# A change to a kernel

A Trainium2 kernel in Tile for eight cores. Each change is traced through the code before it is run; then its result is given, and at the end why.

## The inputs

From the reference program:

~~~python
D_MODEL = 2048
BATCH = 1
SEQ = 512
DEPTH = 2
NORM_EPS = 1e-6
BLOCK = 128
LRU_WIDTH = 1024
LRU_BLOCKS = 8
LRU_BLOCK_DIM = LRU_WIDTH // LRU_BLOCKS
CONV_WIDTH = 4
LRU_C = 8.0
SWA_Q_HEADS = 16
SWA_KV_HEADS = 2
SWA_HEAD_DIM = 64
SWA_GROUP = SWA_Q_HEADS // SWA_KV_HEADS
SWA_WIDTH = SWA_Q_HEADS * SWA_HEAD_DIM
SWA_KV_WIDTH = SWA_KV_HEADS * SWA_HEAD_DIM
WINDOW = 128
EVEN_SPLITS = [LRU_WIDTH, LRU_WIDTH, SWA_WIDTH, SWA_KV_WIDTH, SWA_KV_WIDTH, SWA_WIDTH]
EVEN_IN = sum(EVEN_SPLITS)
EVEN_MIX = LRU_WIDTH + SWA_WIDTH
MLA_HEADS = 8
MLA_Q_RANK = 768
MLA_KV_RANK = 512
MLA_NOPE = 128
MLA_ROPE = 64
MLA_V = 128
MLA_WIDTH = MLA_HEADS * MLA_V
ROPE_THETA = 10000.0
DIFF_HEADS = 8
DIFF_QK = 64
DIFF_V = 2 * DIFF_QK
DIFF_QK_WIDTH = DIFF_HEADS * 2 * DIFF_QK
DIFF_WIDTH = DIFF_HEADS * DIFF_V
DIFF_LAYER_IDX = 1
DIFF_LAMBDA_INIT = 0.8 - 0.6 * math.exp(-0.3 * DIFF_LAYER_IDX)
ODD_IN = sum(ODD_SPLITS)
ODD_MIX = MLA_WIDTH + DIFF_WIDTH
~~~

The reference program's inputs, by name, type and shape, before any split over the cores:

~~~text
x: bfloat16 [1, 512, 2048]
norm_gains: bfloat16 [2, 2048]
final_norm_gain: bfloat16 [2048]
l0_w_in: bfloat16 [2048, 4352]
l0_conv_w: bfloat16 [4, 1024]
l0_conv_b: bfloat16 [1024]
l0_gate_x_w: bfloat16 [8, 128, 128]
l0_gate_x_b: bfloat16 [8, 128]
l0_gate_a_w: bfloat16 [8, 128, 128]
l0_gate_a_b: bfloat16 [8, 128]
l0_lru_lambda: bfloat16 [1024]
l0_sinks: bfloat16 [16]
l0_w_out: bfloat16 [2048, 2048]
l1_w_in: bfloat16 [2048, 6464]
l1_q_norm: bfloat16 [768]
l1_w_uq: bfloat16 [768, 1536]
l1_kv_norm: bfloat16 [512]
l1_w_ukv: bfloat16 [512, 2048]
l1_lambda_q1: bfloat16 [64]
l1_lambda_k1: bfloat16 [64]
l1_lambda_q2: bfloat16 [64]
l1_lambda_k2: bfloat16 [64]
l1_subln: bfloat16 [128]
l1_w_out: bfloat16 [2048, 2048]
~~~

## The kernel

This version passes the check below. Parts that the changes do not touch are left out, as marked.

~~~python
import math
import ml_dtypes
import numpy as np
import concourse.bass as bass
from concourse import mybir
from concourse.replica_groups import get_cc_xor_peer_info
AL = mybir.AluOpType
AF = mybir.ActivationFunctionType
AX = mybir.AxisListType
BF = mybir.dt.bfloat16
F16 = mybir.dt.float16
F32 = mybir.dt.float32
I32 = mybir.dt.int32
ALLC = ("core_a", "core_b", "hbm")
LAMBDA_INIT = 0.8 - 0.6 * math.exp(-0.3)
NEG = -1e9
def input_shard_spec():
    return {
        "final_norm_gain": (ALLC,),
        "l0_conv_w": (None, ALLC),
        "l0_conv_b": (ALLC,),
        "l0_gate_x_w": (ALLC, None, None),
# ... lines 23 to 34 left out
def _consts():
# ... lines 36 to 45 left out
    csq = np.concatenate([cos, cos, -sin, sin], 0).astype(np.float32)
    tk = np.zeros((96, 1024), np.float32)
    sel = np.zeros((96, 258), np.float32)
    for r in range(8):
# ... lines 50 to 61 left out
        sel[12 * r + 10, 257] = sel[12 * r + 11, 257] = 1.0
    return cb, csq, tk, sel.astype(np.float16)
def kernel(tc, ins, outs):
    nc = tc.nc
# ... lines 66 to 74 left out
    with tc.sbuf_pool(name="sb", bufs=1) as sb, tc.psum_pool(name="ps", bufs=1) as ps:
        def TB(shape, dt, name):
            return sb.tile(shape, dt, name=name)
        p0c = tc.sbuf_pool(name="p0", bufs=1)
        p0 = p0c.__enter__()
        def T0(shape, dt, name):
            return p0.tile(shape, dt, name=name)
        def PA(name, dt=F32):
            return ps.tile([128, 512], dt, name=name, tag="A", bufs=4)
        def PS(name, dt=F32):
            return ps.tile([128, 512 if dt == F32 else 1024], dt, name=name, tag="S", bufs=2)
        def PT(name, dt=F32):
            return ps.tile([128, 512 if dt == F32 else 1024], dt, name=name, tag="T", bufs=2)
        x_d = ins["x"][0].rearrange("(t p) d -> p t d", p=128)
        w0 = ins["l0_w_in"][:].rearrange("(k p) c -> p k c", p=128)
        w1 = ins["l1_w_in"][:].rearrange("(k p) c -> p k c", p=128)
        prm = TB([32, 128], BF, "prm")
        nc.vector.memset(prm[:], 0.0)
        lamc = TB([128, 1], BF, "lamc")
        nc.scalar.dma_start(lamc[:], ins["l0_lru_lambda"][:, None])
        cb = TB([128, 384], BF, "cb")
        nc.scalar.dma_start(cb[:], cb_d[:])
        nc.scalar.dma_start(prm[0:16, :], ins["norm_gains"][0].rearrange("(r c) -> r c", c=128))
        identb = cb[:, 0:128]
        xn = T0([128, 4, 2048], BF, "xn")
        wx = T0([128, 16, 128], BF, "wx")
        wq = T0([128, 16, 128], BF, "wq")
        wkv = T0([128, 16, 128], BF, "wkv")
        def ldx(j):
            nc.sync.dma_start(xn[:, :, 256 * j:256 * j + 256], x_d[:, :, 256 * j:256 * j + 256])
        for j in range(4):
            ldx(j)
        nc.sync.dma_start(wx[:, 0:8, :], w0[:, 0:8, bass.ds(pid * 128, 128)])
# ... lines 108 to 112 left out
        nc.sync.dma_start(wq[:], w0[:, :, bass.ds(pid * 128 + 2048, 128)])
        nc.gpsimd.dma_start(prm[16:20, :], ins["l0_conv_w"][:])
        nc.gpsimd.dma_start(prm[20:21, :], ins["l0_conv_b"][None, :])
        nc.gpsimd.dma_start(prm[21:22, :], ins["l0_gate_x_b"][:])
        nc.gpsimd.dma_start(prm[22:23, :], ins["l0_gate_a_b"][:])
        nc.gpsimd.dma_start(prm[24:25, :], ins["l1_subln"][None, :])
        wgx = TB([128, 128], BF, "wgx")
        wga = TB([128, 128], BF, "wga")
        nc.gpsimd.dma_start(wgx[:], ins["l0_gate_x_w"][0])
        nc.gpsimd.dma_start(wga[:], ins["l0_gate_a_w"][0])
        rows = TB([1, 1024], BF, "rows")
        nc.gpsimd.dma_start(rows[0:1, 160:162], ins["l0_sinks"][None, :])
        wlg = T0([128, 16, 128], BF, "wlg")
        nc.sync.dma_start(wlg[:], w0[:, :, bass.ds(pid * 128 + 1024, 128)])
        wsg = T0([128, 16, 128], BF, "wsg")
        nc.sync.dma_start(wsg[:], w0[:, :, bass.ds(pid * 128 + 3328, 128)])
        nc.sync.dma_start(rows[0:1, 0:96], ins["l1_q_norm"][None, :])
        nc.sync.dma_start(rows[0:1, 96:160], ins["l1_kv_norm"][None, :])
        nc.sync.dma_start(rows[0:1, 256:512], ins["final_norm_gain"][None, :])
        for i, n in enumerate(("l1_lambda_q1", "l1_lambda_k1", "l1_lambda_q2", "l1_lambda_k2")):
            nc.sync.dma_start(rows[0:1, 512 + 64 * i:576 + 64 * i], ins[n][None, :])
        xo = T0([128, 4, 256], BF, "xo")
        nc.sync.dma_start(xo[:], x_d[:, :, bass.ds(pid * 256, 256)])
        g1r = TB([2, 128], BF, "g1r")
        nc.sync.dma_start(g1r[:], ins["norm_gains"][1].rearrange("(r c) -> r c", c=128)[bass.ds(pid * 2, 2), :])
        wo0 = T0([128, 16, 256], BF, "wo0")
        nc.sync.dma_start(wo0[:], ins["l0_w_out"][:].rearrange("(k p) c -> p k c", p=128))
        wlat = TB([128, 16, 168], BF, "wlat")
        nc.sync.dma_start(wlat[:, :, 0:96], w1[:, :, bass.ds(pid * 96, 96)])
        nc.sync.dma_start(wlat[:, :, 96:160], w1[:, :, bass.ds(pid * 64 + 768, 64)])
        nc.sync.dma_start(wlat[:, :, 160:168], w1[:, :, bass.ds(pid * 8 + 1280, 8)])
        wl1 = {n: sb.tile([128, 16, 128], BF, name="w_" + n) for n in ("dq", "dk", "dv", "mg", "dg")}
        wl1_off = {"dq": 2368, "dk": 3392, "dv": 4416, "mg": 1344, "dg": 5440}
        wuq = TB([128, 6, 256], BF, "wuq")
        wukv = TB([128, 4, 256], BF, "wukv")
        wo1 = TB([128, 16, 256], BF, "wo1")
        sel = TB([96, 258], F16, "sel")
        def gated(dst, src, after):
            if after is not None:
                idx = tuple([slice(0, 1)] + [0] * (len(dst.shape) - 2) + [slice(0, 1)])
                nc.gpsimd.tensor_copy(dst[idx], after)
            nc.sync.dma_start(dst, src)
        def load_w1(n, after):
            gated(wl1[n][:], w1[:, :, bass.ds(pid * 128 + wl1_off[n], 128)], after)
        load_w1("dq", None)
        load_w1("dk", None)
        ya_all = TB([128, 8, 512], F16, "ya_all")
        yb_all = TB([128, 8, 512], F16, "yb_all")
# ... lines 161 to 164 left out
        gkv = TB([128, 4, 512], F16, "gkv")
        g3 = TB([96, 512], F16, "g3")
        yd_all = ya_all
        rcv = [hxf[t // 2][:, 2064 * (t % 2):2064 * (t % 2) + 2064].bitcast(F32).rearrange("p (r f) -> p r f", r=8) for t in range(4)]
        for h in hxf:
            nc.gpsimd.memset(h[:, 4096:4128], 0.0)
        identh = TB([128, 128], F16, "identh")
        onesf = TB([128, 128], F32, "onesf")
        onesb = TB([128, 128], BF, "onesb")
        p1_box = []
        def newton(v, n, name, scale, eps):
            vv = sb.tile([128, n], F32, name=name + "_v")
            nc.vector.tensor_scalar(vv[:], v, scale, eps, op0=AL.mult, op1=AL.add)
            y = sb.tile([128, n], F32, name=name + "_y")
            nc.vector.tensor_scalar(y[:].bitcast(I32), vv[:].bitcast(I32), -0.5, 1597463007.0, op0=AL.mult, op1=AL.add)
            a = sb.tile([128, n], F32, name=name + "_a")
            for _ in range(2):
                nc.vector.scalar_tensor_tensor(a[:], y[:], -0.5, y[:], op0=AL.mult, op1=AL.mult)
                nc.vector.tensor_tensor(a[:], a[:], vv[:], op=AL.mult)
                nc.vector.scalar_tensor_tensor(y[:], a[:], 1.5, y[:], op0=AL.add, op1=AL.mult)
            return y, vv
        def bcast_cols(col, name):
            hl = sb.tile([128, 2, 4], BF, name=name + "_hl")
            nc.vector.tensor_copy(hl[:, 0, :], col)
            nc.vector.tensor_tensor(hl[:, 1, :], col, hl[:, 0, :], op=AL.subtract)
            p = PT(name + "_p")
            for t in range(4):
                for e in range(2):
                    nc.tensor.matmul(p[:, 128 * t:128 * t + 128], lhsT=hl[:, e, t:t + 1].to_broadcast([128, 128]), rhs=identb, start=(e == 0), stop=(e == 1))
            r = (p1_box[0] if p1_box else sb).tile([128, 512], F32, name=name)
            nc.scalar.copy(r[:], p[:])
            return r
        with tc.manual_schedule(engines={mybir.EngineType.PE}), tc.collective(
            replica_groups=groups,
            shared_outs=[t[:] for t in (ya_all, yb_all, hxf[0], hxf[1], ssq_all, gq, gkv, g3)],
            sems=17,
        ) as cc:
            sems = iter(cc.sems)
            def allgather(dst, src, pattern, **sizes):
                s = next(sems)
                inc = cc.remote_dma_broadcast_einops(dst, src, remote_sem=s, repeat=pattern, sizes=sizes or None)
                cc.wait_inc(s, inc, acquire=[dst])
            queue = []
            def push(cost, fn):
                queue.append((cost, fn))
            def fill(n):
                while queue and (n > 0 or queue[0][0] == 0):
                    c, fn = queue.pop(0)
                    fn()
                    n -= c
            def drain():
                fill(10 ** 6)
            def mm_t(dst, w, kt, rhs, st, sp):
                nc.tensor.matmul(dst[:], lhsT=w[:, kt, :], rhs=rhs, start=st, stop=sp)
            epsc = TB([128, 1], F32, "epsc")
            nc.vector.memset(epsc[:], 1e-6)
            nc.vector.memset(onesf[:], 1.0)
            nc.vector.memset(onesb[:], 1.0)
            nc.vector.tensor_copy(identh[:], identb)
            g0p = PT("g0p", BF)
            nc.tensor.transpose(g0p[:, 0:16], prm[0:16, :], identb[0:16, 0:16])
            g0c = TB([128, 16], F32, "g0c")
            nc.vector.tensor_copy(g0c[:], g0p[:, 0:16])
            hT = T0([128, 16, 512], BF, "hT")
            pzx = PA("pzx")
            ssq0 = TB([128, 4, 3], F32, "ssq0")
            sqj = T0([128, 1024], BF, "sqj")
            sqv = T0([128, 1024], BF, "sqv")
            sp4 = TB([128, 2], F32, "sp4")
            nc.scalar.activation(sp4[:, 0:1], lamc[:], AF.Softplus, scale=-1.0)
            nc.scalar.activation(sqj[:, 0:1], sp4[:, 0:1], AF.Sqrt)
            nc.vector.tensor_scalar(sp4[:, 1:2], sp4[:, 0:1], -4.0, None, op0=AL.mult)
            nc.vector.tensor_scalar(sp4[:, 0:1], sp4[:, 0:1], 4.0, None, op0=AL.mult)
            def xtr(j):
# ... lines 239 to 246 left out
                if j in (3, 5, 7):
                    c0, c1 = {3: (0, 1024), 5: (1024, 1536), 7: (1536, 2048)}[j]
                    for t in range(4):
                        if j != 5 and t == 3:
                            nc.vector.tensor_tensor_reduce(out=sqv[:, 0:c1 - c0], in0=xn[:, t, c0:c1], in1=xn[:, t, c0:c1], scale=1.0, scalar=0.0,
                                                           op0=AL.mult, op1=AL.add, accum_out=ssq0[:, t, j // 2 - 1:j // 2])
                        else:
                            nc.scalar.activation(sqj[:, 0:c1 - c0], xn[:, t, c0:c1], AF.Square, accum_out=ssq0[:, t, j // 2 - 1:j // 2])
            def zx(kt):
                mm_t(pzx, wx, kt, hT[:, kt, :], kt == 0, kt == 15)
            for j in range(4):
                xtr(j)
            kz = T0([128, 2, 512], F16, "kz")
            nc.gpsimd.memset(kz[:], 0.0)
            vz = T0([128, 4, 2, 128], F16, "vz")
            nc.gpsimd.memset(vz[:], 0.0)
            xin = T0([128, 516], F16, "xin")
            nc.gpsimd.memset(xin[:, 0:3], 0.0)
# ... lines 265 to 299 left out
                    def f(t=t, k4=k4):
                        for kt in range(4 * k4, 4 * k4 + 4):
                            nc.tensor.matmul(pzkv[:, 128 * t:128 * t + 128], lhsT=hT[:, kt, 128 * t:128 * t + 128], rhs=wkv[:, kt, :], start=(kt == 0), stop=(kt == 15))
                    push(1, f)
            kk = T0([128, 4, 128], F16, "kk")
            def kv_out():
                zkv = pzkv[:].rearrange("p (t c) -> p t c", t=4)
                r0b = r0[:].unsqueeze(2).to_broadcast([128, 4, 64])
                nc.vector.tensor_tensor(kk[:, :, 0:64], zkv[:, :, 0:64], r0b, op=AL.mult)
                nc.vector.tensor_tensor(vz[:, :, 0, 0:64], zkv[:, :, 64:128], r0b, op=AL.mult)
                nc.gpsimd.tensor_copy(kk[:, :, 64:128], kk[:, :, 0:64])
                nc.gpsimd.tensor_copy(vz[:, :, 1, 64:128], vz[:, :, 0, 0:64])
            push(0, kv_out)
            def k_tr():
                ktp = PT("ktp", F16)
                for t in range(4):
                    nc.tensor.transpose(ktp[:, 128 * t:128 * t + 128], kk[:, t, :], identh[:])
                nc.scalar.copy(kz[0:64, 0, :], ktp[0:64, 0:512])
                nc.vector.tensor_copy(kz[64:128, 1, :], ktp[64:128, 0:512])
# ... lines 319 to 361 left out
            def ya_out():
                nc.vector.tensor_tensor(gl[:], pzl[:], rb0[:], op=AL.mult)
                nc.scalar.activation(tl[:], gl[:], AF.Tanh, scale=0.5)
                nc.vector.scalar_tensor_tensor(gl[:], tl[:], 1.0, gl[:], op0=AL.add, op1=AL.mult)
                nc.vector.scalar_tensor_tensor(ya[:], hh[:], 0.5, gl[:], op0=AL.mult, op1=AL.mult)
                allgather(ya_all[:], ya[:], "R p f -> S p R f")
# ... lines 368 to 371 left out
            def gs_out():
                nc.vector.tensor_tensor(gs[:], pzs[:], rb0[:], op=AL.mult)
                nc.scalar.activation(ts_[:], gs[:], AF.Tanh, scale=0.5)
                nc.vector.scalar_tensor_tensor(gs[:], ts_[:], 1.0, gs[:], op0=AL.add, op1=AL.mult)
# ... lines 376 to 398 left out
            def swa_tr(n):
                tpp = PT("tpp", F16)
                lo = 0 if n else 128
                for h in range(2):
                    for b in range(lo // 128, 2):
                        nc.tensor.transpose(tpp[:, 256 * h + 128 * b:256 * h + 128 * b + 128], pw[:, n, h, 128 * b:128 * b + 128], identh[:])
                if n:
                    nc.scalar.copy(pwT[:, n, :, :].rearrange("p a b -> p (a b)"), tpp[:, 0:512])
                else:
                    for h in range(2):
                        nc.vector.tensor_copy(pwT[:, n, 2 * h + 1, :], tpp[:, 256 * h + 128:256 * h + 256])
            def swa_pv(n):
                todo = [(h, b) for h in range(2) for b in range(0 if n else 1, 2)]
                for i, (h, b) in enumerate(todo):
                    nc.tensor.matmul(po[:, 128 * n:128 * n + 128], lhsT=vz[:, n - 1 + b, h, :], rhs=pwT[:, n, 2 * h + b, :], start=(i == 0), stop=(i == len(todo) - 1))
            px = {}
            def px_res(m):
                px[m] = PA("px%d" % m)
                for t in range(4):
                    nc.tensor.matmul(px[m][:, 128 * t:128 * t + 128], lhsT=xo[:, t, 128 * m:128 * m + 128], rhs=identb, start=(t == 0), stop=False)
            def px_a(m, r):
                nc.tensor.matmul(px[m][:], lhsT=wo0[:, r, 128 * m:128 * m + 128], rhs=ya_all[:, r, :], start=False, stop=False)
# ... lines 421 to 483 left out
            dkz = TB([128, 2, 512], F16, "dkz")
            nc.gpsimd.memset(dkz[:], 0.0)
            p0c.__exit__(None, None, None)
            p1c = tc.sbuf_pool(name="p1", bufs=1, reuse_waits="tile")
            p1 = p1c.__enter__()
            p1_box.append(p1)
            def T1(shape, dt, name):
                return p1.tile(shape, dt, name=name)
            csq = T1([128, 512], F32, "csq")
            tk = T1([96, 1024], F32, "tk")
            plat = [PA("plat0"), PA("plat1")]
            pdq, pdk = PA("pdq"), PA("pdk")
            pdv = {}
            def latd(t):
                return plat[t // 2][:, 168 * (t % 2):168 * (t % 2) + 168]
            def nat(m, r, dst, w, n, per):
                for t in range(4):
                    nc.tensor.matmul(dst(t), lhsT=hx[m][:, r, 128 * t:128 * t + 128], rhs=w[:, 2 * r + m, :n],
                                     start=(m == 0 and r == 0 and t % per == 0), stop=(m == 1 and r == 7 and t % per == per - 1))
            def tra(m, r, dst, w):
                mm_t(dst, w, 2 * r + m, hx[m][:, r, :], m == 0 and r == 0, m == 1 and r == 7)
            def lat_m(m):
                for r in range(8):
                    nat(m, r, latd, wlat, 168, 2)
            def dv_m(m, r):
                if m == 0 and r == 0:
                    pdv["p"] = PA("pdv")
                nat(m, r, lambda t: pdv["p"][:, 128 * t:128 * t + 128], wl1["dv"], 128, 4)
            sc_m = 192.0 ** -0.5
            lat_m(0)
            for r in range(8):
                tra(0, r, pdq, wl1["dq"])
            for r in range(8):
                tra(0, r, pdk, wl1["dk"])
            lat_m(1)
            for r in range(4):
                tra(1, r, pdq, wl1["dq"])
            ps1 = PT("ps1")
            for t in range(4):
                nc.tensor.matmul(ps1[:, t:t + 1], lhsT=ssq_all[:, 128 * t:128 * t + 128], rhs=onesf[0:8, 0:1], start=True, stop=True)
            r1, _ = newton(ps1[:, 0:4], 4, "nr1", 1.0 / 2048, 1e-6)
            r1s = T1([128, 4], F32, "r1s")
            nc.vector.tensor_tensor(r1s[:], r1[:], inv0[:], op=AL.mult)
            for r in range(4, 8):
                tra(1, r, pdq, wl1["dq"])
            for r in range(4):
                tra(1, r, pdk, wl1["dk"])
            rb1 = bcast_cols(r1s[:], "rb1")
            gated(wuq[:, :, 0:192], ins["l1_w_uq"][:].rearrange("(p t) c -> p t c", t=6), r1s[0:1, 1:2])
            gated(wukv[:], ins["l1_w_ukv"][:].rearrange("(p t) c -> p t c", t=4), r1s[0:1, 2:3])
            gated(csq[:], csq_d[:], r1s[0:1, 0:1])
            gated(tk[:], tk_d[:], r1s[0:1, 1:2])
            gated(sel[:], sel_d[:], r1s[0:1, 2:3])
            nc.gpsimd.tensor_copy(wuq[:, :, 192:224], wuq[:, :, 160:192])
            nc.gpsimd.tensor_copy(wuq[:, :, 224:256], wuq[:, :, 128:160])
            lath = T1([128, 4, 172], F16, "lath")
            lss = T1([128, 4, 2], F32, "lss")
# ... lines 541 to 543 left out
            for t in range(4):
                nc.scalar.activation(lsj[:, 0:96], latd(t)[:, 0:96], AF.Square, scale=r1s[:, t:t + 1], accum_out=lss[:, t, 0:1])
                nc.scalar.activation(lsj[:, 0:64], latd(t)[:, 96:160], AF.Square, scale=r1s[:, t:t + 1], accum_out=lss[:, t, 1:2])
            for i in range(2):
                nc.vector.tensor_tensor(lath[:, 2 * i:2 * i + 2, 160:168], plat[i][:, 0:336].rearrange("p (t c) -> p t c", t=2)[:, :, 160:168],
                                        r1s[:, 2 * i:2 * i + 2].unsqueeze(2).to_broadcast([128, 2, 8]), op=AL.mult)
            lh = lath[:, :, 168:172].rearrange("p t (a b) -> p t a b", b=2)
            nc.vector.tensor_copy(lh[:, :, :, 0], lss[:])
            nc.vector.tensor_tensor(lh[:, :, :, 1], lss[:], lh[:, :, :, 0], op=AL.subtract)
            sA, sB = T1([96, 512], F16, "sA"), T1([76, 512], F16, "sB")
            for r in range(4, 8):
                tra(1, r, pdk, wl1["dk"])
# ... lines 556 to 561 left out
            for t in range(4):
                nc.tensor.transpose(tpl[0:96, 128 * t:128 * t + 128], lath[:, t, 0:96], identh[:])
            nc.vector.tensor_copy(sA[:], tpl[0:96, 0:512])
            allgather(gq[:], sA[:], "R (i t) s -> S (R i) t s", t=6)
            dv = T1([128, 4, 128], F16, "dv")
            for m in range(2):
                for r in range(8):
                    push(1, lambda m=m, r=r: dv_m(m, r))
            push(0, lambda: nc.vector.tensor_tensor(dv[:], pdv["p"][:].rearrange("p (t c) -> p t c", t=4), r1s[:].unsqueeze(2).to_broadcast([128, 4, 128]), op=AL.mult))
            def lat_b():
                tplb = PT("tplb", F16)
                for t in range(4):
                    nc.tensor.transpose(tplb[0:76, 128 * t:128 * t + 128], lath[:, t, 96:172], identh[:])
                nc.scalar.copy(sB[:], tplb[0:76, 0:512])
                allgather(gkv[:], sB[0:64, :], "R (i t) s -> S (R i) t s", t=4)
                allgather(g3[:], sB[64:76, :], "R p s -> S (R p) s")
            pdg = PA("pdg")
            for m in range(2):
                for r in range(8):
                    push(1, lambda m=m, r=r: nat(m, r, lambda t: pdg[:, 128 * t:128 * t + 128], wl1["dg"], 128, 4))
            gd, td = T1([128, 4, 128], F32, "gd"), T1([128, 4, 128], F32, "td")
            def gd_out():
                nc.vector.tensor_tensor(gd[:], pdg[:].rearrange("p (t c) -> p t c", t=4), r1s[:].unsqueeze(2).to_broadcast([128, 4, 128]), op=AL.mult)
                nc.scalar.activation(td[:], gd[:], AF.Tanh, scale=0.5)
                nc.vector.scalar_tensor_tensor(gd[:], td[:], 1.0, gd[:], op0=AL.add, op1=AL.mult)
            push(0, gd_out)
            pqn, pqr, pkn, pvm, pmg = {}, {}, {}, {}, {}
            qn, qr, kn, krT = (T1([128, 512], F16, n) for n in ("qn", "qr", "kn", "krT"))
            vm = T1([128, 4, 128], F16, "vm")
            rr = {}
            gm, tm = T1([128, 512], F32, "gm"), T1([128, 512], F32, "tm")
            def stats():
                psl = PT("psl")
                for t in range(4):
                    nc.tensor.matmul(psl[:, 2 * t:2 * t + 2], lhsT=g3[:, 128 * t:128 * t + 128], rhs=sel[:, 256:258], start=True, stop=True)
                lsv = T1([128, 2, 4], F32, "lsv")
                pslv = psl[:, 0:8].rearrange("p (t a) -> p t a", a=2)
                nc.vector.tensor_scalar(lsv[:, 0, :], pslv[:, :, 0], 1.0 / 768, None, op0=AL.mult)
                nc.vector.tensor_scalar(lsv[:, 1, :], pslv[:, :, 1], 1.0 / 512, None, op0=AL.mult)
                rr["rqk"], _ = newton(lsv[:].rearrange("p a t -> p (a t)"), 8, "nrq", 1.0, 1e-6)
            def stats_b():
                rqk = rr["rqk"]
                rr["q"] = bcast_cols(rqk[:, 0:4], "rbq")
                rr["k"] = bcast_cols(rqk[:, 4:8], "rbk")
                rr["csr"] = T1([128, 512], F32, "csr")
                nc.gpsimd.tensor_tensor(rr["csr"][:], csq[:], rr["q"][:], op=AL.mult)
            krc = T1([96, 2, 512], F16, "krc")
            def kr_pre():
                nc.gpsimd.tensor_tensor(krc[:, 0, :], g3[:], tk[:, 0:512], op=AL.mult)
                nc.gpsimd.tensor_tensor(krc[:, 1, :], g3[:], tk[:, 512:1024], op=AL.mult)
            def kr():
                pkr = PT("pkr")
                nc.tensor.matmul(pkr[:], lhsT=sel[:, 0:128], rhs=krc[:, 0, :], start=True, stop=False)
                nc.tensor.matmul(pkr[:], lhsT=sel[:, 128:256], rhs=krc[:, 1, :], start=False, stop=True)
                nc.scalar.copy(krT[:], pkr[:])
            def up(box, name, w, c0, g, t, nt):
                if t == 0:
                    box["p"] = PA(name)
                nc.tensor.matmul(box["p"][:], lhsT=w[:, t, c0:c0 + 128], rhs=g[:, t, :], start=(t == 0), stop=(t == nt - 1))
            push(0, kr_pre)
            for t in range(6):
                push(1, lambda t=t: up(pqn, "pqn", wuq, 0, gq, t, 6))
            for t in range(4):
                push(1, lambda t=t: up(pkn, "pkn", wukv, 0, gkv, t, 4))
            push(1, stats_b)
            push(0, lambda: nc.vector.scalar_tensor_tensor(qn[:], pqn["p"][:], sc_m, rr["q"][:], op0=AL.mult, op1=AL.mult))
            push(0, lambda: nc.vector.tensor_tensor(kn[:], pkn["p"][:], rr["k"][:], op=AL.mult))
            for t in range(6):
                push(1, lambda t=t: up(pqr, "pqr", wuq, 128, gq, t, 6))
            push(0, lambda: nc.vector.scalar_tensor_tensor(qr[:], pqr["p"][:], sc_m, rr["csr"][:], op0=AL.mult, op1=AL.mult))
            push(1, kr)
            for m in range(2):
                for r in range(8):
                    def f(m=m, r=r):
                        if m == 0 and r == 0:
                            pmg["p"] = PA("pmg")
                        tra(m, r, pmg["p"], wl1["mg"])
                    push(1, f)
            def gm_out():
                nc.vector.tensor_tensor(gm[:], pmg["p"][:], rb1[:], op=AL.mult)
                nc.scalar.activation(tm[:], gm[:], AF.Tanh, scale=0.5)
                nc.vector.scalar_tensor_tensor(gm[:], tm[:], 1.0, gm[:], op0=AL.add, op1=AL.mult)
            push(0, gm_out)
            for s_ in range(4):
                def f(s_=s_):
                    if s_ == 0:
                        pvm["p"] = PA("pvm")
                    for t in range(4):
                        nc.tensor.matmul(pvm["p"][:, 128 * s_:128 * s_ + 128], lhsT=gkv[:, t, 128 * s_:128 * s_ + 128], rhs=wukv[:, t, 128:256], start=(t == 0), stop=(t == 3))
                push(1, f)
            push(0, lambda: nc.vector.tensor_tensor(vm[:], pvm["p"][:].rearrange("p (t c) -> p t c", t=4), rr["rqk"][:, 4:8].unsqueeze(2).to_broadcast([128, 4, 128]), op=AL.mult))
            pod = {}
            pd_ = T1([128, 2, 4, 512], F16, "pd_")
            std = T1([128, 4, 8], F32, "std")
            aT = T1([128, 4, 512], F16, "aT")
            od = T1([128, 4, 128], F32, "od")
            odq = T1([128, 128], F32, "odq")
            def diff_sc(i):
                n = 128 * (i + 1)
                sc2 = []
                for c in range(2):
                    sc = PS("scd")
                    sc2.append(sc)
                    nc.tensor.matmul(sc[:, 0:n], lhsT=dqT[:, 128 * i:128 * i + 128], rhs=dkz[:, c, 0:n], start=True, stop=False)
                    nc.tensor.matmul(sc[:, n - 128:n], lhsT=identb, rhs=cb[:, 256:384], start=False, stop=True)
                    nc.vector.tensor_reduce(std[:, i, c:c + 1], sc[:, 0:n], axis=AX.X, op=AL.max, negate=True)
                    nc.scalar.activation(pd_[:, c, i, 0:n], sc[:, 0:n], AF.Exp, bias=std[:, i, c:c + 1], accum_out=std[:, i, 2 + c:3 + c])
                nc.vector.reciprocal(std[:, i, 4:6], std[:, i, 2:4])
                nc.vector.scalar_tensor_tensor(std[:, i, 6:7], std[:, i, 5:6], nlam[:, 0:1], std[:, i, 2:3], op0=AL.mult, op1=AL.mult)
                nc.vector.scalar_tensor_tensor(pd_[:, 0, i, 0:n], pd_[:, 1, i, 0:n], std[:, i, 6:7], pd_[:, 0, i, 0:n], op0=AL.mult, op1=AL.add)
            def diff_tr(i):
                n = 128 * (i + 1)
                tpd = PT("tpd", F16)
                for b in range(i + 1):
                    nc.tensor.transpose(tpd[:, 128 * b:128 * b + 128], pd_[:, 0, i, 128 * b:128 * b + 128], identh[:])
                nc.scalar.copy(aT[:, i, 0:n], tpd[:, 0:n])
            def diff_pv(i):
                if not pod:
                    pod["p"] = PA("pod")
                for b in range(i + 1):
                    nc.tensor.matmul(pod["p"][:, 128 * i:128 * i + 128], lhsT=aT[:, i, 128 * b:128 * b + 128], rhs=dv[:, b, :], start=(b == 0), stop=(b == i))
                nc.vector.tensor_scalar(od[:, i, :], pod["p"][:, 128 * i:128 * i + 128], std[:, i, 4:5], None, op0=AL.mult)
                nc.scalar.activation(odq[:], od[:, i, :], AF.Square, accum_out=std[:, i, 7:8])
            fill(5)
            diff_sc(3)
            fill(3)
            lat_b()
            load_w1("mg", sB[0:1, 3:4])
            gated(wo1[:], ins["l1_w_out"][:].rearrange("(k p) c -> p k c", p=128), sB[0:1, 4:5])
            fill(7)
            diff_sc(2)
            fill(7)
            diff_tr(3)
            fill(5)
            diff_pv(3)
            diff_sc(1)
            fill(4)
            diff_tr(2)
            stats()
            fill(4)
            diff_pv(2)
            diff_sc(0)
            fill(4)
            diff_tr(1)
            fill(4)
            diff_pv(1)
            diff_tr(0)
            fill(4)
            diff_pv(0)
            rd, _ = newton(std[:, :, 7], 4, "nrd", 1.0 / 128, 1e-6)
            nc.vector.tensor_tensor(od[:], od[:], gd[:], op=AL.mult)
            ydn = T1([128, 4, 128], F16, "ydn")
            nc.vector.tensor_tensor(ydn[:], od[:], rd[:].unsqueeze(2).to_broadcast([128, 4, 128]), op=AL.mult)
            yd = T1([128, 512], F16, "yd")
            def yd_out():
                tpy = PT("tpy", F16)
                for t in range(4):
                    nc.tensor.transpose(tpy[:, 128 * t:128 * t + 128], ydn[:, t, :], identh[:])
                nc.vector.tensor_scalar(yd[:], tpy[:, 0:512], subl[:, 0:1], None, op0=AL.mult)
                allgather(yd_all[:], yd[:], "R p f -> S p R f")
            pm = T1([128, 4, 512], F16, "pm")
            pmT = T1([128, 4, 512], F16, "pmT")
            stm = T1([128, 4, 4], F32, "stm")
            yc = [T1([128, 128], F16, "yc%d" % t) for t in range(4)]
            yc_t = yb_all[:].rearrange("p r f -> p (r f)").rearrange("p (t r f) -> p t r f", t=4, r=8)
            pf = {}
            def mla_sc(i):
                n = 128 * (i + 1)
                q0 = slice(128 * i, 128 * i + 128)
                sc = PS("scm")
                nc.tensor.matmul(sc[:, 0:n], lhsT=qn[:, q0], rhs=kn[:, 0:n], start=True, stop=False)
                nc.tensor.matmul(sc[:, 0:n], lhsT=qr[:, q0], rhs=krT[:, 0:n], start=False, stop=False)
                nc.tensor.matmul(sc[:, n - 128:n], lhsT=identb, rhs=cb[:, 256:384], start=False, stop=True)
                nc.vector.tensor_reduce(stm[:, i, 0:1], sc[:, 0:n], axis=AX.X, op=AL.max, negate=True)
                nc.scalar.activation(pm[:, i, 0:n], sc[:, 0:n], AF.Exp, bias=stm[:, i, 0:1], accum_out=stm[:, i, 1:2])
                nc.vector.reciprocal(stm[:, i, 1:2], stm[:, i, 1:2])
                nc.vector.tensor_scalar(pm[:, i, 0:n], pm[:, i, 0:n], stm[:, i, 1:2], None, op0=AL.mult)
            def mla_tr(i):
                n = 128 * (i + 1)
                tpm = PT("tpm", F16)
                for b in range(i + 1):
                    nc.tensor.transpose(tpm[:, 128 * b:128 * b + 128], pm[:, i, 128 * b:128 * b + 128], identh[:])
                nc.scalar.copy(pmT[:, i, 0:n], tpm[:, 0:n])
            def mla_pv(i):
                q0 = slice(128 * i, 128 * i + 128)
                poc = PT("poc")
                for b in range(i + 1):
                    nc.tensor.matmul(poc[:, 0:128], lhsT=vm[:, b, :], rhs=pmT[:, i, 128 * b:128 * b + 128], start=(b == 0), stop=(b == i))
                nc.vector.scalar_tensor_tensor(yc[i][:], poc[:, 0:128], 0.5, gm[:, q0], op0=AL.mult, op1=AL.mult)
                allgather(yc_t[:, i], yc[i][:], "R p f -> S p R f")
            def pf_d(t, r4):
                tt = slice(128 * t, 128 * t + 128)
                if r4 == 0:
                    pf[t] = PA("pf%d" % t)
                    for m in range(2):
                        nc.tensor.matmul(pf[t][:, 128 * m:128 * m + 128], lhsT=x1b[:, m, tt], rhs=identb, start=(m == 0), stop=False)
                for r in range(4 * r4, 4 * r4 + 4):
                    nc.tensor.matmul(pf[t][:, 0:256], lhsT=yd_all[:, r, tt], rhs=wo1[:, 8 + r, :], start=False, stop=False)
            out_d = out[0].rearrange("(t p) d -> t p d", p=128)
            snd = [rcv[t][:, 0, :] for t in range(4)]
            def gather_to_rank0(t):
                s = next(sems)
                for arm in tc.SwitchCoreId([mybir.EngineType.Pool], n=128):
                    rank = arm.logical % 8
                    if rank:
                        peer = get_cc_xor_peer_info(arm.logical, rank)
                        cc.remote_dma(rcv[t][:, rank, :], snd[t], remote_sem=s, pid=peer.peer_pid,
                                      routing_id=peer.peer_routing_id, dma_engine_mask=peer.peer_dma_mask)
                    else:
                        total = 0
                        for r in range(1, 8):
                            total += get_cc_xor_peer_info(arm.logical + r, r).peer_dma_mask.bit_count()
                        cc.wait_inc(s, total, acquire=[rcv[t]])
            fsq = T1([128, 256], F32, "fsq")
            fst = T1([128, 4], F32, "fst")
            def fin(t):
                for r in range(8):
                    nc.tensor.matmul(pf[t][:, 0:256], lhsT=yc_t[:, t, r, :], rhs=wo1[:, r, :], start=False, stop=(r == 7))
                nc.vector.tensor_tensor(snd[t][:, 0:128].bitcast(BF), pf[t][:, 0:256], gbc[:, 256:512], op=AL.mult)
                nc.scalar.activation(fsq[:], pf[t][:, 0:256], AF.Square, accum_out=snd[t][:, 128:129])
                gather_to_rank0(t)
            def fin_b(t):
                nc.vector.tensor_reduce(fst[:, t:t + 1], rcv[t][:, :, 128], axis=AX.X, op=AL.add)
                rf = T1([128, 1], F32, "rf%d" % t)
                nc.scalar.activation(rf[:], fst[:, t:t + 1], AF.Sqrt, bias=epsc[:, 0:1], scale=1.0 / 2048)
                nc.vector.reciprocal(rf[:], rf[:])
                ob = p1.tile([128, 8, 256], BF, name="ob%d" % t)
                nc.vector.tensor_scalar(ob[:], rcv[t][:, :, 0:128].bitcast(BF), rf[:, 0:1], None, op0=AL.mult)
                nc.sync.dma_start(out_d[t], ob[:].rearrange("p r c -> p (r c)"))
            for t in (3, 2, 1, 0):
                for r4 in range(2):
                    push(2, lambda t=t, r4=r4: pf_d(t, r4))
            fill(7)
            mla_sc(3)
            mla_sc(2)
            fill(3)
            yd_out()
            fill(14)
            mla_tr(3)
            mla_sc(1)
            fill(2)
            mla_pv(3)
            mla_tr(2)
            mla_sc(0)
            fill(2)
            mla_pv(2)
            mla_tr(1)
            fill(2)
            mla_pv(1)
            mla_tr(0)
            fill(2)
            mla_pv(0)
            drain()
            nc.scalar.activation(fsq[:, 0:1], stm[:, 0, 1:2], AF.Sqrt)
            with tc.manual_schedule(engines={mybir.EngineType.PE, mybir.EngineType.DVE, mybir.EngineType.Activation}):
                for t in (3, 2, 1, 0):
                    fin(t)
                for t in (3, 2, 1, 0):
                    fin_b(t)
            p1c.__exit__(None, None, None)
~~~

## The check

Each version is built for the chip and then run in the instruction-level simulator with its race detector on. The run must end, and the outputs must be finite and agree with the reference within bounds. A version can fail by a data race, a semaphore race, a deadlock, NaN or inf, wrong values, a read of memory that it has not written, or a refusal by the build. The simulator fills memory that was never written with NaN and refuses most reads of bytes that still belong to an earlier tile. Tile gives a tile its slot at its first write; tiles of one tag take their slots in the order in which the code first writes them, while other ready work may be reordered; a deadlock over slots is found when the kernel is built.

## Change 1, to the kernel above

~~~diff
--- before.py
+++ after.py
@@ -91,10 +91,10 @@
         prm = TB([32, 128], BF, "prm")
         nc.vector.memset(prm[:], 0.0)
         lamc = TB([128, 1], BF, "lamc")
-        nc.scalar.dma_start(lamc[:], ins["l0_lru_lambda"][:, None])
         cb = TB([128, 384], BF, "cb")
         nc.scalar.dma_start(cb[:], cb_d[:])
         nc.scalar.dma_start(prm[0:16, :], ins["norm_gains"][0].rearrange("(r c) -> r c", c=128))
+        nc.scalar.dma_start(lamc[:], ins["l0_lru_lambda"][:, None])
         identb = cb[:, 0:128]
         xn = T0([128, 4, 2048], BF, "xn")
         wx = T0([128, 16, 128], BF, "wx")
@@ -171,18 +171,14 @@
         identh = TB([128, 128], F16, "identh")
         onesf = TB([128, 128], F32, "onesf")
         onesb = TB([128, 128], BF, "onesb")
+        mhalf = TB([128, 4], F32, "mhalf")
         p1_box = []
-        def newton(v, n, name, scale, eps):
+        def rsq(v, n, name, scale):
             vv = sb.tile([128, n], F32, name=name + "_v")
-            nc.vector.tensor_scalar(vv[:], v, scale, eps, op0=AL.mult, op1=AL.add)
+            nc.vector.tensor_scalar(vv[:], v, scale, 1e-6, op0=AL.mult, op1=AL.add)
             y = sb.tile([128, n], F32, name=name + "_y")
-            nc.vector.tensor_scalar(y[:].bitcast(I32), vv[:].bitcast(I32), -0.5, 1597463007.0, op0=AL.mult, op1=AL.add)
-            a = sb.tile([128, n], F32, name=name + "_a")
-            for _ in range(2):
-                nc.vector.scalar_tensor_tensor(a[:], y[:], -0.5, y[:], op0=AL.mult, op1=AL.mult)
-                nc.vector.tensor_tensor(a[:], a[:], vv[:], op=AL.mult)
-                nc.vector.scalar_tensor_tensor(y[:], a[:], 1.5, y[:], op0=AL.add, op1=AL.mult)
-            return y, vv
+            nc.gpsimd.tensor_tensor(y[:], vv[:], mhalf[:, 0:n], op=AL.pow)
+            return y
         def bcast_cols(col, name):
             hl = sb.tile([128, 2, 4], BF, name=name + "_hl")
             nc.vector.tensor_copy(hl[:, 0, :], col)
@@ -197,7 +193,7 @@
         with tc.manual_schedule(engines={mybir.EngineType.PE}), tc.collective(
             replica_groups=groups,
             shared_outs=[t[:] for t in (ya_all, yb_all, hxf[0], hxf[1], ssq_all, gq, gkv, g3)],
-            sems=17,
+            sems=20,
         ) as cc:
             sems = iter(cc.sems)
             def allgather(dst, src, pattern, **sizes):
@@ -218,6 +214,7 @@
                 nc.tensor.matmul(dst[:], lhsT=w[:, kt, :], rhs=rhs, start=st, stop=sp)
             epsc = TB([128, 1], F32, "epsc")
             nc.vector.memset(epsc[:], 1e-6)
+            nc.gpsimd.memset(mhalf[:], -0.5)
             nc.vector.memset(onesf[:], 1.0)
             nc.vector.memset(onesb[:], 1.0)
             nc.vector.tensor_copy(identh[:], identb)
@@ -521,7 +518,7 @@
             ps1 = PT("ps1")
             for t in range(4):
                 nc.tensor.matmul(ps1[:, t:t + 1], lhsT=ssq_all[:, 128 * t:128 * t + 128], rhs=onesf[0:8, 0:1], start=True, stop=True)
-            r1, _ = newton(ps1[:, 0:4], 4, "nr1", 1.0 / 2048, 1e-6)
+            r1 = rsq(ps1[:, 0:4], 4, "nr1", 1.0 / 2048)
             r1s = T1([128, 4], F32, "r1s")
             nc.vector.tensor_tensor(r1s[:], r1[:], inv0[:], op=AL.mult)
             for r in range(4, 8):
@@ -596,15 +593,13 @@
                     nc.tensor.matmul(psl[:, 2 * t:2 * t + 2], lhsT=g3[:, 128 * t:128 * t + 128], rhs=sel[:, 256:258], start=True, stop=True)
                 lsv = T1([128, 2, 4], F32, "lsv")
                 pslv = psl[:, 0:8].rearrange("p (t a) -> p t a", a=2)
-                nc.vector.tensor_scalar(lsv[:, 0, :], pslv[:, :, 0], 1.0 / 768, None, op0=AL.mult)
-                nc.vector.tensor_scalar(lsv[:, 1, :], pslv[:, :, 1], 1.0 / 512, None, op0=AL.mult)
-                rr["rqk"], _ = newton(lsv[:].rearrange("p a t -> p (a t)"), 8, "nrq", 1.0, 1e-6)
+                nc.vector.tensor_scalar(lsv[:, 0, :], pslv[:, :, 0], 1.0 / 768, 1e-6, op0=AL.mult, op1=AL.add)
+                nc.vector.tensor_scalar(lsv[:, 1, :], pslv[:, :, 1], 1.0 / 512, 1e-6, op0=AL.mult, op1=AL.add)
+                rr["rqk"] = T1([128, 8], F32, "rqk")
+                nc.gpsimd.tensor_tensor(rr["rqk"][:, 4:8], lsv[:, 1, :], mhalf[:], op=AL.pow)
+                nc.gpsimd.tensor_tensor(rr["rqk"][:, 0:4], lsv[:, 0, :], mhalf[:], op=AL.pow)
             def stats_b():
-                rqk = rr["rqk"]
-                rr["q"] = bcast_cols(rqk[:, 0:4], "rbq")
-                rr["k"] = bcast_cols(rqk[:, 4:8], "rbk")
-                rr["csr"] = T1([128, 512], F32, "csr")
-                nc.gpsimd.tensor_tensor(rr["csr"][:], csq[:], rr["q"][:], op=AL.mult)
+                rr["k"] = bcast_cols(rr["rqk"][:, 4:8], "rbk")
             krc = T1([96, 2, 512], F16, "krc")
             def kr_pre():
                 nc.gpsimd.tensor_tensor(krc[:, 0, :], g3[:], tk[:, 0:512], op=AL.mult)
@@ -621,14 +616,14 @@
             push(0, kr_pre)
             for t in range(6):
                 push(1, lambda t=t: up(pqn, "pqn", wuq, 0, gq, t, 6))
+            push(0, lambda: nc.scalar.mul(qn[:], pqn["p"][:], sc_m))
             for t in range(4):
                 push(1, lambda t=t: up(pkn, "pkn", wukv, 0, gkv, t, 4))
             push(1, stats_b)
-            push(0, lambda: nc.vector.scalar_tensor_tensor(qn[:], pqn["p"][:], sc_m, rr["q"][:], op0=AL.mult, op1=AL.mult))
             push(0, lambda: nc.vector.tensor_tensor(kn[:], pkn["p"][:], rr["k"][:], op=AL.mult))
             for t in range(6):
                 push(1, lambda t=t: up(pqr, "pqr", wuq, 128, gq, t, 6))
-            push(0, lambda: nc.vector.scalar_tensor_tensor(qr[:], pqr["p"][:], sc_m, rr["csr"][:], op0=AL.mult, op1=AL.mult))
+            push(0, lambda: nc.vector.scalar_tensor_tensor(qr[:], pqr["p"][:], sc_m, csq[:], op0=AL.mult, op1=AL.mult))
             push(1, kr)
             for m in range(2):
                 for r in range(8):
@@ -681,44 +676,20 @@
                 for b in range(i + 1):
                     nc.tensor.matmul(pod["p"][:, 128 * i:128 * i + 128], lhsT=aT[:, i, 128 * b:128 * b + 128], rhs=dv[:, b, :], start=(b == 0), stop=(b == i))
                 nc.vector.tensor_scalar(od[:, i, :], pod["p"][:, 128 * i:128 * i + 128], std[:, i, 4:5], None, op0=AL.mult)
-                nc.scalar.activation(odq[:], od[:, i, :], AF.Square, accum_out=std[:, i, 7:8])
-            fill(5)
-            diff_sc(3)
-            fill(3)
-            lat_b()
-            load_w1("mg", sB[0:1, 3:4])
-            gated(wo1[:], ins["l1_w_out"][:].rearrange("(k p) c -> p k c", p=128), sB[0:1, 4:5])
-            fill(7)
-            diff_sc(2)
-            fill(7)
-            diff_tr(3)
-            fill(5)
-            diff_pv(3)
-            diff_sc(1)
-            fill(4)
-            diff_tr(2)
-            stats()
-            fill(4)
-            diff_pv(2)
-            diff_sc(0)
-            fill(4)
-            diff_tr(1)
-            fill(4)
-            diff_pv(1)
-            diff_tr(0)
-            fill(4)
-            diff_pv(0)
-            rd, _ = newton(std[:, :, 7], 4, "nrd", 1.0 / 128, 1e-6)
-            nc.vector.tensor_tensor(od[:], od[:], gd[:], op=AL.mult)
+                nc.scalar.activation(odq[:], od[:, i, :], AF.Square, scale=128.0 ** -0.5, accum_out=std[:, i, 7:8])
+                nc.vector.tensor_scalar(std[:, i, 7:8], std[:, i, 7:8], 1e-6, None, op0=AL.add)
+                nc.gpsimd.tensor_tensor(rd[:, i:i + 1], std[:, i, 7:8], mhalf[:, 0:1], op=AL.pow)
+            rd = T1([128, 4], F32, "rd")
             ydn = T1([128, 4, 128], F16, "ydn")
-            nc.vector.tensor_tensor(ydn[:], od[:], rd[:].unsqueeze(2).to_broadcast([128, 4, 128]), op=AL.mult)
-            yd = T1([128, 512], F16, "yd")
-            def yd_out():
+            yd = [T1([128, 128], F16, "yd%d" % t) for t in range(4)]
+            yd_t = yd_all[:].rearrange("p r f -> p (r f)").rearrange("p (t r f) -> p t r f", t=4, r=8)
+            def ydn_out(i):
+                nc.vector.scalar_tensor_tensor(ydn[:, i, :], od[:, i, :], rd[:, i:i + 1], gd[:, i, :], op0=AL.mult, op1=AL.mult)
+            def yd_out(i):
                 tpy = PT("tpy", F16)
-                for t in range(4):
-                    nc.tensor.transpose(tpy[:, 128 * t:128 * t + 128], ydn[:, t, :], identh[:])
-                nc.vector.tensor_scalar(yd[:], tpy[:, 0:512], subl[:, 0:1], None, op0=AL.mult)
-                allgather(yd_all[:], yd[:], "R p f -> S p R f")
+                nc.tensor.transpose(tpy[:, 0:128], ydn[:, i, :], identh[:])
+                nc.scalar.activation(yd[i][:], tpy[:, 0:128], AF.Copy, scale=subl[:, 0:1])
+                allgather(yd_t[:, i], yd[i][:], "R p f -> S p R f")
             pm = T1([128, 4, 512], F16, "pm")
             pmT = T1([128, 4, 512], F16, "pmT")
             stm = T1([128, 4, 4], F32, "stm")
@@ -733,7 +704,8 @@
                 nc.tensor.matmul(sc[:, 0:n], lhsT=qr[:, q0], rhs=krT[:, 0:n], start=False, stop=False)
                 nc.tensor.matmul(sc[:, n - 128:n], lhsT=identb, rhs=cb[:, 256:384], start=False, stop=True)
                 nc.vector.tensor_reduce(stm[:, i, 0:1], sc[:, 0:n], axis=AX.X, op=AL.max, negate=True)
-                nc.scalar.activation(pm[:, i, 0:n], sc[:, 0:n], AF.Exp, bias=stm[:, i, 0:1], accum_out=stm[:, i, 1:2])
+                nc.vector.tensor_tensor(stm[:, i, 0:1], stm[:, i, 0:1], rr["rqk"][:, i:i + 1], op=AL.mult)
+                nc.scalar.activation(pm[:, i, 0:n], sc[:, 0:n], AF.Exp, bias=stm[:, i, 0:1], scale=rr["rqk"][:, i:i + 1], accum_out=stm[:, i, 1:2])
                 nc.vector.reciprocal(stm[:, i, 1:2], stm[:, i, 1:2])
                 nc.vector.tensor_scalar(pm[:, i, 0:n], pm[:, i, 0:n], stm[:, i, 1:2], None, op0=AL.mult)
             def mla_tr(i):
@@ -756,7 +728,7 @@
                     for m in range(2):
                         nc.tensor.matmul(pf[t][:, 128 * m:128 * m + 128], lhsT=x1b[:, m, tt], rhs=identb, start=(m == 0), stop=False)
                 for r in range(4 * r4, 4 * r4 + 4):
-                    nc.tensor.matmul(pf[t][:, 0:256], lhsT=yd_all[:, r, tt], rhs=wo1[:, 8 + r, :], start=False, stop=False)
+                    nc.tensor.matmul(pf[t][:, 0:256], lhsT=yd_t[:, t, r, :], rhs=wo1[:, 8 + r, :], start=False, stop=False)
             out_d = out[0].rearrange("(t p) d -> t p d", p=128)
             snd = [rcv[t][:, 0, :] for t in range(4)]
             def gather_to_rank0(t):
@@ -788,34 +760,73 @@
                 ob = p1.tile([128, 8, 256], BF, name="ob%d" % t)
                 nc.vector.tensor_scalar(ob[:], rcv[t][:, :, 0:128].bitcast(BF), rf[:, 0:1], None, op0=AL.mult)
                 nc.sync.dma_start(out_d[t], ob[:].rearrange("p r c -> p (r c)"))
-            for t in (3, 2, 1, 0):
-                for r4 in range(2):
-                    push(2, lambda t=t, r4=r4: pf_d(t, r4))
-            fill(7)
+            fill(5)
+            diff_sc(3)
+            fill(6)
+            lat_b()
+            load_w1("mg", sB[0:1, 3:4])
+            gated(wo1[:], ins["l1_w_out"][:].rearrange("(k p) c -> p k c", p=128), sB[0:1, 4:5])
+            fill(5)
+            diff_sc(2)
+            fill(5)
+            diff_tr(3)
+            fill(4)
+            diff_pv(3)
+            diff_sc(1)
+            fill(4)
+            diff_tr(2)
+            stats()
+            fill(5)
+            diff_pv(2)
+            diff_sc(0)
+            fill(4)
+            ydn_out(3)
+            diff_tr(1)
+            yd_out(3)
+            fill(4)
+            ydn_out(2)
+            diff_pv(1)
+            diff_tr(0)
+            fill(4)
+            diff_pv(0)
+            ydn_out(1)
+            yd_out(2)
+            fill(6)
             mla_sc(3)
             mla_sc(2)
+            fill(4)
+            ydn_out(0)
+            yd_out(1)
             fill(3)
-            yd_out()
-            fill(14)
             mla_tr(3)
             mla_sc(1)
-            fill(2)
-            mla_pv(3)
+            yd_out(0)
+            fill(4)
             mla_tr(2)
             mla_sc(0)
-            fill(2)
+            drain()
+            nc.scalar.activation(fsq[:, 0:1], stm[:, 0, 1:2], AF.Sqrt)
+            pf_d(3, 0)
+            mla_pv(3)
             mla_pv(2)
             mla_tr(1)
-            fill(2)
+            pf_d(3, 1)
             mla_pv(1)
             mla_tr(0)
-            fill(2)
+            pf_d(2, 0)
             mla_pv(0)
-            drain()
-            nc.scalar.activation(fsq[:, 0:1], stm[:, 0, 1:2], AF.Sqrt)
+            pf_d(2, 1)
             with tc.manual_schedule(engines={mybir.EngineType.PE, mybir.EngineType.DVE, mybir.EngineType.Activation}):
-                for t in (3, 2, 1, 0):
-                    fin(t)
-                for t in (3, 2, 1, 0):
-                    fin_b(t)
+                fin(3)
+                pf_d(1, 0)
+                pf_d(1, 1)
+                fin(2)
+                pf_d(0, 0)
+                pf_d(0, 1)
+                fin(1)
+                fin_b(3)
+                fin(0)
+                fin_b(2)
+                fin_b(1)
+                fin_b(0)
             p1c.__exit__(None, None, None)
~~~

### Trace

1. Hunks, in order.
 - The `lamc` DMA moves behind `cb` and `prm` on the scalar queue.
 - `newton` becomes `rsq`, a Pool `pow` with a new tile `mhalf` [128,4] F32.
 - `sems` goes 17 to 20, and `mhalf` gets a Pool memset to -0.5.
 - `r1` comes from `rsq`.
 - `stats` builds `rqk` in p1 by two Pool pows, and `stats_b` keeps only `rbk`.
 - `qn` becomes a ScalarE multiply and `qr` uses `csq` directly.
 - `diff_pv` gets eps and a pow per block. `yd` becomes four [128,128] tiles, with view `yd_t` of `ya_all`.
 - `mla_sc` applies the query norm as Exp scale, and `pf_d` reads `yd_t`.
 - The calls and fills are moved, and `fin`, `fin_b` and `pf_d` are interleaved.

2. `lamc`: its reader is `nc.scalar.activation(sp4[:, 0:1], lamc[:], AF.Softplus, scale=-1.0)`, traced later than the DMA. The tile dependency carries that order, so queue position does not matter.

3. Is `mhalf` written before each read? `nc.gpsimd.memset(mhalf[:], -0.5)` fills all four columns ahead of `ps1`. The readers use `mhalf[:, 0:n]` with n = 4, `mhalf[:]` against `lsv[:, 1, :]` of [128,4], and `mhalf[:, 0:1]` against `std[:, i, 7:8]`. Shapes agree. All pow operands are SBUF F32 tiles: `vv`, `lsv`, `std`. The Trainium skill says GpSimd cannot touch PSUM. The PSUM reads (`ps1`, `psl`) remain in `nc.vector.tensor_scalar`, so the rule is met. Whether pow is offered for a Pool `tensor_tensor` the skill does not say.

4. Does anything still call `newton`? The printed callers are `nr1`, `nrq` and `nrd`; all three are replaced. The lines that make `r0` and `inv0` are left out, so a call there is not visible. The early Sqrt warm-up on `sqj` and the `epsc` tile would suit a Sqrt form for layer 0, but this is not proof.

5. Semaphores. Allgathers before: `ya`, `gq`, `gkv`, `g3`, `yd` and four `yc` are printed, nine; four `gather_to_rank0` make 13. The other `shared_outs` (`yb_all`, two `hxf`, `ssq_all`) account for 4, giving 17. `yd` now runs four times, so 20. Each `next(sems)` is used once, so no wait can be met by another transfer's increments.

6. Queue, by costs: dv 16, dg 16, pqn 6, pkn 4, stats_b 1, pqr 6, kr 1, pmg 16, pvm 4, total 70. `fill` also runs zero-cost heads.
 - fill 5, 6, 5: count 16, so the `dv` copy runs before `diff_pv(3)` at 25. `lat_b` stands at 11.
 - fill 5, 4, 4: 29, then `stats()`.
 - fill 5: 34; `gd_out` and `kr_pre` run at 32, after `lat_b` supplied `g3`.
 - fill 4: 38, `qn` is written. `ydn_out(3)` follows with `gd`, `od` and `rd` column 3 written.
 - fill 4: 42. fill 4: `stats_b` at 43, then `kn`; count 46.
 - fill 6: 52, passing `qr` at 49 and `kr` at 50. `mla_sc(3)` comes next with `qn`, `kn`, `qr`, `krT` all written.
 - fill 4, 3, 4: 63; `drain` finishes `gm_out` and `vm` before `mla_pv(3)`.
 `stats` at 29 precedes `stats_b`, so `rr["rqk"]` exists.

7. Name order: `diff_pv` uses `rd`, assigned below it. Its first call now stands after `rd = T1(...)`, so the closure finds it. `ydn_out(1)` follows `diff_pv(1)`, and `ydn_out(0)` follows `diff_pv(0)`.

8. Tag A, four slots, in first-write order: pdv, pdg, pod, pqn, pkn, pqr, pmg, pvm, pf3, pf2, pf1, pf0. Taking the harshest rotation, pmg (first write at 51) needs pod, whose last reader belongs to `diff_pv(0)` at 46. pkn needs pdv, read at 16. pf1 needs pmg and pf0 needs pvm, both read during `drain`. Every release depends on earlier PE work. pkn waits for `rbk`, whose matmul comes before pqr on PE, and pqr needs only pdg's slot. No cycle.

9. Tag T, two slots: psl, tpd, tpy(3), tpd, `rbk_p`, tpy(2), pkr, tpy(1), tpm and so on. Each is emptied by an ACT or DVE instruction whose other inputs, where it has any, are earlier: `subl`, `gm`. `rbk_p` needs `rqk`, made from psl through DVE and Pool, with no later PE work. S behaves likewise: `mla_sc(1)` needs only the Exp and reduce of `mla_sc(3)`.

10. Arithmetic of `mla_sc`. Score partition p in block i is token 128i+p, and `psl` puts token 128t+p at columns 2t and 2t+1, the first of which reaches column t of `rqk` through `lsv[:, 0, :]`, so `rqk[:, i:i+1]` is the right scalar. `negate=True` yields -max; times positive rq it gives the bias, and Exp(rq·sc - rq·max) stays at most 1. The mask added before scaling is now multiplied by rq; its value lies in `_consts`, left out, but rq of usual size keeps a -1e9 scale mask negligible. Per-partition bias and scale are what the skill describes for ACTIVATE. For the diff norm, Square with scale 128^-0.5 sums to the mean, plus 1e-6; `od` is still ungated when squared. Equal to before.

11. Can a peer's `yd` overwrite `ya_all` while `px_a` reads it? A sender of `yd` has received every rank's `hx`, which results from `px`, so each rank's `px_a` reads precede it. `yd_t[:, t, r, :]` is read with the layout written by `yd_t[:, i]`, 1024 columns each, disjoint.

12. `snd`/`rcv` lie over `hxf`. A peer's `fin(3)` needs rank 0's `yc[3]`, which reads `gm`, which follows all `pmg` matmuls; dv, dg, lat, dq and dk come earlier on PE. So rank 0 no longer reads `hx` when rows arrive.

13. `fin_b(3)` now precedes `fin(0)` on DVE and ACT. Rank 0 then waits for peers' t=3 rows; peers send these after their own `fin(3)`, and their inputs `yc`, `yd` left rank 0 earlier. No loop. `rcv[3]` and `snd[0]` are in different `hxf` tiles.

14. `pf` groups: one bank each, first matmul `start=True` clears the bank, the m=1 half overwrites, later ones add; `mla_pv` between them writes tag T. Space shrinks: `rbq` and `csr` (2 KiB each) go.

15. Weighing. No printed line shows a fault. The riskiest new access is the piecewise `yd` send into `ya_all`, closed by the `hx` dependency of step 11. Residual risks are Pool pow legality and an unseen `newton` call. A pass is expected.

Verdict before the run: it passes the check (chance of passing: 81 in 100).

### Result

The version passed the check.

## Why change 1 passed

A near version read memory that it had not written, or went out of bounds:

~~~text
concourse.bass_interp.WorkerFailure: Worker process crashed during simulation: 1 (exit code 1), 2 (exit code 1), 3 (exit code 1), 4 (exit code 1), 5 (exit code 1), 6 (exit code 1), 7 (exit code 1), 8 (exit code 1)
Worker 1 raised RuntimeError: Attempt to read data for sbuf tensor gd_912 (id: 102) accessed memory that's potentially conflicting with
- xn_112 (line 81, id: 9)
(The other workers' errors are in this exception's `raised`, and on stderr.)
~~~

From that version to this one:

~~~diff
--- before.py
+++ after.py
@@ -680,9 +680,10 @@
                 nc.vector.tensor_scalar(std[:, i, 7:8], std[:, i, 7:8], 1e-6, None, op0=AL.add)
                 nc.gpsimd.tensor_tensor(rd[:, i:i + 1], std[:, i, 7:8], mhalf[:, 0:1], op=AL.pow)
-                nc.vector.scalar_tensor_tensor(ydn[:, i, :], od[:, i, :], rd[:, i:i + 1], gd[:, i, :], op0=AL.mult, op1=AL.mult)
             rd = T1([128, 4], F32, "rd")
             ydn = T1([128, 4, 128], F16, "ydn")
             yd = [T1([128, 128], F16, "yd%d" % t) for t in range(4)]
             yd_t = yd_all[:].rearrange("p r f -> p (r f)").rearrange("p (t r f) -> p t r f", t=4, r=8)
+            def ydn_out(i):
+                nc.vector.scalar_tensor_tensor(ydn[:, i, :], od[:, i, :], rd[:, i:i + 1], gd[:, i, :], op0=AL.mult, op1=AL.mult)
             def yd_out(i):
                 tpy = PT("tpy", F16)
@@ -780,11 +781,14 @@
             diff_sc(0)
             fill(4)
+            ydn_out(3)
             diff_tr(1)
             yd_out(3)
             fill(4)
+            ydn_out(2)
             diff_pv(1)
             diff_tr(0)
             fill(4)
             diff_pv(0)
+            ydn_out(1)
             yd_out(2)
             fill(6)
@@ -792,4 +796,5 @@
             mla_sc(2)
             fill(4)
+            ydn_out(0)
             yd_out(1)
             fill(3)
~~~

The place most easily broken is the gate `gd`. It gets its only values in `gd_out`, a zero-cost entry behind 16 `dv` and 16 `dg` entries, so it runs when the fills reach 32.

The first use now stands in `ydn_out(3)`. The fills before it are 5, 6, 5, 5, 4, 4, 5, 4, a sum of 38, so `gd_out` has been issued and Tile orders the read behind it.

The near version had that multiply, with `gd[:, i, :]`, at the end of `diff_pv`. `diff_pv(3)` is called when the fills sum to 25, before `gd_out`. The read was therefore traced ahead of any write. `gd` is a p1 tile and p1 opens after p0 closes, so its bytes were still those of `xn`, a p0 tile. The message names exactly that pair, `gd_912` and `xn_112`.

Moving the line into `ydn_out`, called from 38 on, is the whole repair. `diff_pv(2)` at 34 would already have been late enough; only block 3 was early. In the kernel before the change, the only read of `gd` outside `gd_out` came after all the `diff_pv` calls, with the fills at 47.

The deciding rule comes from the code's queue order and the stated check: a tile must be written before it is read.

The trace in hindsight. The forecast was right. Step 6 decided it: it places `gd_out` at 32 and `ydn_out(3)` after 38, recounted and correct, and it states that `gd` is written by then. Step 7 closes the matching question for `rd`. The weighing names the `yd` send as the riskiest access, while the near run shows that `gd` was the tighter one. Step 4's open doubt is settled: no unseen `newton` call remains. Pool `pow` is accepted by the build and simulator; a chip run is not shown. Steps 10 and 11 rest partly on left-out lines: the mask values in `_consts`, and how `hx` comes from `px`. Step 5 infers four allgathers that are not printed.

To carry over. When a deferred-queue kernel moves a read earlier, sum the `fill` counts up to the new call and compare with the queue position of the closure that first writes the tile.
